# A change to a kernel

A Trainium2 kernel in Tile. Each change is traced through the code before it is run; then its result is given, and at the end why.

## The inputs

From the reference program:

~~~python
D_MODEL = 1024
BATCH = 1
SEQ = 256
DEPTH = 2
MIX_WIDTH = D_MODEL
NSA_WIDTH = MIX_WIDTH // 2
MLSTM_WIDTH = MIX_WIDTH - NSA_WIDTH
NSA_HEADS = 8
NSA_KV_HEADS = 2
NSA_HEAD_DIM = NSA_WIDTH // NSA_HEADS
NSA_BRANCHES = 3
CMP_LEN = 32
CMP_STRIDE = 16
CMP_HIDDEN = 128
SEL_BLOCK = 64
SEL_TOP = 16
WINDOW = 512
Q_BLOCK = 128
FORCE_BONUS = 1e4
NEG_INF = -1e30
MLSTM_HEADS = 4
MLSTM_HEAD_DIM = MLSTM_WIDTH // MLSTM_HEADS
MLSTM_CHUNK = 64
CONV_WIDTH = 4
D_FF = 2816
N_EXPERTS = 8
TOP_K = 2
D_FF_EXPERT = 3584
MOE_BLOCK = 256
EPS = 1e-6
N_DENSE_LAYERS = (DEPTH + 1) // 2
N_MOE_LAYERS = DEPTH // 2
NSA_KV_COLS = 2 * NSA_BRANCHES * NSA_KV_HEADS * NSA_HEAD_DIM
IN_SIZES = (NSA_WIDTH, NSA_KV_COLS, NSA_HEADS * NSA_BRANCHES, 2 * MLSTM_WIDTH, MLSTM_WIDTH, MLSTM_WIDTH, MLSTM_HEADS, MLSTM_HEADS)
IN_COLS = sum(IN_SIZES)
kernel_name = 'hybrid_nsa_mlstm_moe_block'
~~~

The reference program's inputs, by name, type and shape:

~~~text
x: float32 [1, 256, 1024]
c: float32 [1, 1024]
ada_w: float32 [2, 1024, 6144]
ada_b: float32 [2, 6144]
norm_mix_g: float32 [2, 1024]
norm_ffn_g: float32 [2, 1024]
w_in: float32 [2, 1024, 3360]
b_in: float32 [2, 3360]
cmp_pe: float32 [2, 2, 32, 64]
cmp_w1: float32 [2, 2, 2048, 128]
cmp_w2: float32 [2, 2, 128, 64]
conv_w: float32 [2, 4, 1024]
conv_b: float32 [2, 1024]
mlstm_norm_g: float32 [2, 512]
w_out: float32 [2, 1024, 1024]
ffn_w_gate: float32 [1, 1024, 2816]
ffn_w_up: float32 [1, 1024, 2816]
ffn_w_down: float32 [1, 2816, 1024]
router_w: float32 [1, 1024, 8]
moe_w_gate: float32 [1, 8, 1024, 3584]
moe_w_up: float32 [1, 8, 1024, 3584]
moe_w_down: float32 [1, 8, 3584, 1024]
final_norm_g: float32 [1024]
~~~

## The kernel

This version passes the check below. Parts that the changes do not touch are left out, as marked.

~~~python
from contextlib import ExitStack
import numpy as np
import concourse.bass as bass
import concourse.tile as tile
from concourse import mybir
from concourse._compat import with_exitstack
FT = mybir.dt.float32
FR = mybir.dt.float32r
I32 = mybir.dt.int32
U32 = mybir.dt.uint32
AF = mybir.ActivationFunctionType
OP = mybir.AluOpType
# ... lines 13 to 17 left out
KC = 8
# ... lines 19 to 31 left out
def block_kernel(ctx, tc, x, cols, rows, ada_w, w_in, cmp_w1, cmp_w2, w_out,
# ... lines 33 to 35 left out
    con = ctx.enter_context(tc.tile_pool(name="con", bufs=1))
    wp = ctx.enter_context(tc.tile_pool(name="wp", bufs=1))
    sm = ctx.enter_context(tc.tile_pool(name="sm", bufs=2))
    pp = ctx.enter_context(tc.tile_pool(name="pp", bufs=1, space=PSUM))
    def bank(tag, bufs):
        return pp.tile([128, 512], FT, name=tag, tag=tag, bufs=bufs)
# ... lines 42 to 45 left out
    def tbank():
        return bank("tr", 2)
# ... lines 48 to 63 left out
    mcp = mcs.enter_context(tc.tile_pool(name="mcp", bufs=1))
    sp = mcs.enter_context(tc.tile_pool(name="st", bufs=2))
# ... lines 66 to 80 left out
    def bias_rows():
        with tc.tile_pool(name="ini0", bufs=1) as ini:
# ... lines 83 to 94 left out
    def constants():
        gp.iota(iota_f, pattern=[[1, 128]], base=1, channel_multiplier=0,
                allow_small_or_imprecise_dtypes=True)
        with tc.tile_pool(name="ini", bufs=1) as ini:
# ... lines 99 to 135 left out
    def raw_tile(a, n):
        w = wp.tile([128, 2048], FT, name="wraw", tag="wraw", bufs=6)
# ... lines 138 to 142 left out
    class Parts:
        def __init__(self, v, a, n, where=None):
            self.v, self.a, self.n = v, a, n
            self.pool, self.tag, self.bufs = where or (wp, "w", 3)
        def new(self, name):
            w = self.pool.tile([128, 2048], FR, name=name, tag=name + self.tag, bufs=self.bufs)
# ... lines 149 to 157 left out
        def both(self):
            return self.hi().lo()
# ... lines 160 to 165 left out
    def ada(l, i, row=None, tag="acc", on_pe=None):
        box = {}
        def tile_step(k2):
            if k2 == 0:
                box["acc"] = con.tile([128, D], FT, name="acc", tag=tag, bufs=1)
# ... lines 171 to 185 left out
        def close():
            if row is None:
                box["ps"] = [tbank(), tbank()]
# ... lines 189 to 192 left out
            box["ps"] = [tbank(), tbank()]
# ... lines 194 to 197 left out
        def end():
# ... lines 199 to 201 left out
            g[l, i] = con.tile([128, D], FT, name="grow", tag="grow", bufs=1)
# ... lines 203 to 216 left out
    def row_of(dst, cols_, whole=None):
# ... lines 218 to 227 left out
        def total():
            for n in range(2):
                ps = tbank()
# ... lines 231 to 236 left out
    class Join:
        def __init__(self, xn, sink=None, add=None, gate=None):
            self.xn, self.sink, self.add, self.gate, self.pool = xn, sink, add, gate, None
# ... lines 240 to 248 left out
        def add_part(self, t, n):
            if self.add:
                sl = slice(n * 512, (n + 1) * 512)
                tmp = self.pool.tile([128, 512], FT, name=f"sg{n}") if self.pool else \
                    sp.tile([128, 512], FT, name="tmp")
                dve.tensor_tensor(tmp, self.add[t][n], self.gate[:, sl], op=OP.mult)
# ... lines 255 to 265 left out
        def turn(self, t, banks=None):
            self.pt = []
            for c4 in range(2):
                pt = banks[c4]() if banks else tbank()
                for c in range(4):
                    k = 4 * c4 + c
                    pe.transpose(pt[:, c * 128:(c + 1) * 128], self.xn[t][:, k * 128:(k + 1) * 128], ident)
                self.pt.append(pt)
            return self.pt
# ... lines 275 to 315 left out
    def mixer(l, hh, hl, mx, first, follow, side, between, after, early_turn):
        bcol = lambda i: col(l, C_BT + i, 1)
        make = mixer_parts(l)[2:] + follow
        ws = list(first)
# ... lines 320 to 338 left out
        en = mx.tile([128, 2, 4], FT, name="en")
# ... lines 340 to 347 left out
        def unit(p, half, ts=(0, 1)):
            g, kq = p // 2, p % 2
            c0, n, kind = GROUPS[g]
            w = ws[p]
# ... lines 352 to 390 left out
        def gates_b():
            lf = st["lf"]
            ps = tbank()
# ... lines 394 to 398 left out
        def decays(h2):
            ps = tbank()
# ... lines 401 to 435 left out
        def evac_conv():
            st["xq"] = []
            for b, ps in enumerate(blocks()):
                xq = mx.tile([128, S + 3], FT, name="xq", bufs=4)
# ... lines 440 to 463 left out
        def squeeze(i):
            ps = tbank()
# ... lines 466 to 471 left out
        def squeezed():
            ps = tbank()
# ... lines 474 to 476 left out
            for i in range(2):
# ... lines 478 to 485 left out
                st["hid", i] = hx, he, hs
        def spread_a(i):
            hx, he, hs = st["hid", i]
            dve.scalar_tensor_tensor(hs[:, :, 0:15], he, 1.0, hx, op0=OP.add, op1=OP.mult)
            if i:
                st["rep"] = sp.tile([128, 2, 4, 16], FT, name="rep", bufs=1)
                dve.tensor_copy(st["rep"], hs[:, :, None, :].to_broadcast([128, 2, 4, 16]))
        def spread_b(i):
            hx, he, hs = st["hid", i]
            ps2 = tbank()
# ... lines 496 to 503 left out
            vr = sp.tile([128, 64], FT, name="vr", bufs=1)
# ... lines 505 to 508 left out
        def pooled_a():
            ps = tbank()
# ... lines 511 to 527 left out
        def pooled_c():
            ps = tbank()
# ... lines 530 to 548 left out
        def peaks(i):
            j = i // 2
            mxv = sp.tile([128, 2, 2], FT, name="mxv")
            sbs = [mx.tile([128, 384], FT, name="sb", bufs=4) for s in range(2)]
# ... lines 553 to 579 left out
        def turn(i):
            sbs, _ = st["sb", i]
            pa, pb = tbank(), tbank()
            for t in range(2):
                for s in range(2):
                    pe.transpose(pa[:, s * 256 + t * 128:s * 256 + (t + 1) * 128],
                                 sbs[s][:, 128 * t:128 * t + 128], ident)
            for s in range(2):
                pe.transpose(pb[:, s * 128:(s + 1) * 128], sbs[s][:, 256:384], ident)
            st["pt", i] = pa, pb
# ... lines 590 to 629 left out
        def flip(hd):
            ps = tbank()
            for o in range(3):
                pe.transpose(ps[:, o * 128:(o + 1) * 128], dm[hd][:, o * 128:(o + 1) * 128], ident)
            stt = mx.tile([128, 384], FT, name="sb", bufs=4)
# ... lines 635 to 645 left out
        def denom():
            dve.tensor_tensor(en, ga, mt, op=OP.add)
            act.activation(en, en, AF.Exp, scale=-1.0)
            dve.scalar_tensor_tensor(rs, rs, -1.0, rs, op0=OP.mult, op1=OP.max)
            dve.tensor_tensor(rs, rs, en, op=OP.max)
# ... lines 651 to 664 left out
        def heads_turn():
            st["y"].append([mx.tile([128, 4, S], FR, name="ym", tag=tag) for tag in ("vm", "om")])
            st["hp"] = []
            for h2 in range(2):
                pv = tbank().rearrange("p (h s) -> p h s", h=2)
# ... lines 670 to 682 left out
        def out_unit(k2, ts):
            yh, yl = st["y"][k2 // 2]
            w = ws[NU + k2]
# ... lines 686 to 711 left out
        for p in range(NU):
# ... lines 713 to 716 left out
            ws.append(make.pop(0)())
            i, im = p - 4, p - 5
            if p == 2:
                ws[3].lo()
# ... lines 721 to 725 left out
            if 0 <= im < 8:
                turn(im)
# ... lines 728 to 758 left out
            if p not in (0, 2):
                ws[p + 1].lo()
            ws[p + 2].hi()
# ... lines 762 to 784 left out
        def piece(p):
            ws.append(make.pop(0)())
# ... lines 787 to 791 left out
        ws[p + 1].lo()
        heads(0)
        heads(1)
        ws[p + 2].hi()
# ... lines 796 to 798 left out
        ws[p + 3].hi()
        ws[p + 2].lo()
        if early_turn:
# ... lines 802 to 804 left out
            ws[p + 3].lo()
# ... lines 806 to 812 left out
            ws[p + 4].hi()
            out_unit(2, (1,))
            ws[p + 4].lo()
            join.turn(0)
            ws[p + 5].hi()
            out_unit(3, (1,))
            join.hand(0, alone=True)
        else:
# ... lines 821 to 824 left out
            ws[p + 3].lo()
            out_unit(2, (0,))
            piece(p + 2)
            ws[p + 4].hi()
# ... lines 829 to 833 left out
            ws[p + 5].hi()
            out_unit(3, (1,))
        return join, ws[NU + 4:]
# ... lines 837 to 843 left out
    def dense_ffn(hh, hl, pool, first, follow, side, between, after):
        nch = FF0 // 256
        ys = [[ybank(0), ybank(1)], [sbank(), sbank()]]
        sg, us, ds = [None] * 2, {}, {}
# ... lines 848 to 856 left out
        def gu_out(t, ps):
            sg[t] = pool.tile([128, 256], FT, name="sg", bufs=4)
            act.activation(sg[t], ps[:, 0:256], AF.Silu)
            dve.tensor_tensor(sg[t], sg[t], ps[:, 256:512], op=OP.mult)
# ... lines 861 to 866 left out
        def ahead(c):
            if c == 0:
                p0 = gu_mm(0)
                between()
                gu_out(0, p0)
                a0 = next_part(1, 0).both()
            else:
                a0 = next_part(c + 1, 0).both()
                p0 = gu_mm(0)
                gu_out(0, p0)
# ... lines 877 to 879 left out
            gu_out(1, p1)
# ... lines 881 to 884 left out
            st["g"] = [a0, next_part(c + 1, 1).both()]
        def turn(c):
            for t in range(2):
                ps = tbank()
                for b in range(2):
                    pe.transpose(ps[:, b * 128:(b + 1) * 128], sg[t][:, b * 128:(b + 1) * 128], ident)
                us[c, t] = pool.tile([128, 2, 256], FR, name="us", bufs=4)
                act.copy(us[c, t][:, 0], ps[:, 0:256])
                dve.tensor_tensor(us[c, t][:, 1], ps[:, 0:256], us[c, t][:, 0].bitcast(FT), op=OP.subtract)
        def down_part(c):
            ds[c] = Parts(load(rows_of(ffn_d[0], c * 256, 2, 0, D), 2, D), 2, D, (pool, "d", 2)).both()
# ... lines 896 to 904 left out
        for c in range(nch):
            turn(c)
# ... lines 907 to 940 left out
    def route(mp, join, hT, pre):
# ... lines 942 to 954 left out
        join.turn(0)
# ... lines 956 to 961 left out
        join.turn(1)
# ... lines 963 to 965 left out
        v8 = mp.tile([128, 2, 8], FT, name="v8")
        i8 = mp.tile([128, 2, 8], U32, name="i8")
# ... lines 968 to 971 left out
        idf = mp.tile([128, 2, 8], FT, name="idf")
        dve.tensor_scalar(idf, i8, 1.0, None, op0=OP.add)
        four = [128, 2, 2, NE]
        oh = mp.tile(four, FT, name="oh")
        dve.tensor_tensor(oh, iota_f[:, None, None, 0:8].to_broadcast(four),
                          idf[:, :, 0:2, None].to_broadcast(four), op=OP.is_equal)
        routed = mp.tile([128, 2, NE], FT, name="routed")
# ... lines 979 to 985 left out
        ew = mp.tile([128, 2, 2], FT, name="ew")
        sw = mp.tile([128, 2], FT, name="sw")
# ... lines 988 to 991 left out
        total = mp.tile([128, NE], FT, name="total")
# ... lines 993 to 1011 left out
    def moe_gu(e, c, kq):
        gu_count[0] += 1
        where = (hold["pool"], "x", 1) if gu_count[0] % 4 == 0 else None
        return Parts(load_gu(moe_g[0, e], moe_u[0, e], c, kq), 4, 512, where)
    def moe_d1(e, c, where=None):
        return Parts(load(rows_of(moe_d[0, e], c * 256, 2, 0, D), 2, D), 2, D, where or (hold["pool"], "d", 1))
    def moe(mp, pre, h2, pos, comb, cnt, twice, shares):
        g2r = mp.tile([128, D], FT, name="g2r")
        gs = [bank(f"g{i}", 1) for i in range(2)]
        sgs = [mp.tile([128, 512], FT, name=f"sg{i}") for i in range(2)]
        uss = [mp.tile([128, 2, 2, 128], FR, name=f"us{i}") for i in range(2)]
        oht = mp.tile([128, 2, 128], FT, name="oht")
        wohs = [mp.tile([128, 2, 128], FT, name=f"woh{i}") for i in range(2)] + [oht]
        sels = [mp.tile([128, 128], FT, name=f"sel{i}") for i in range(3)]
        wts = [mp.tile([128, S], FT, name=f"wt{i}") for i in range(3)]
        io = mp.tile([128, 128], FT, name="io")
        engs = [EN.PE, EN.Activation, EN.DVE]
        nch = FFE // 256
        xs = [mp.tile([128, KC, 2, 128], FR, name="x0", tag="x0"),
              con.tile([128, KC, 2, 128], FR, name="x2", tag="hl"),
              mp.tile([128, KC, 2, 128], FR, name="x1", tag="x1")]
        class Slots:
            def __init__(self, e, blk):
                self.e, self.blk = e, blk
                at = 2 if blk else e % 2
                self.x, self.sel, self.wt, self.woh = xs[at], sels[at], wts[at], wohs[at]
                self.g, self.sg, self.us = gs[blk], sgs[blk], uss[blk]
            def begin(self):
                if self.blk:
                    self.yo = con.tile([128, D], FT, name="yo", tag=("grow", "xn0")[self.e % 2])
                elif self.e % 2:
                    self.ys = [sbank(), sbank()]
                else:
                    self.ys = [ybank(0), ybank(1)]
            def line(self):
                e, blk = self.e, self.blk
                dve.scalar_tensor_tensor(io, up64, twice[:, blk, e:e + 1], iota_f, op0=OP.mult, op1=OP.add)
                if not blk:
                    return pos[:, :, e]
                pb = sm.tile([128, 2], FT, name="pb")
                dve.tensor_scalar(pb, pos[:, :, e], -128.0, None, op0=OP.add)
                return pb
            def places(self):
                pb = self.line()
                for t in range(2):
                    dve.tensor_scalar(oht[:, t], io, pb[:, t:t + 1], None, op0=OP.is_equal)
            def sums(self):
                pr = sm.tile([128, 1], FT, name="pr")
                dve.scalar_tensor_tensor(pr, prow[:, 1:2], twice[:, self.blk, self.e:self.e + 1], prow[:, 0:1],
                                         op0=OP.mult, op1=OP.add)
                dve.tensor_scalar(self.sel, io, pr, None, op0=OP.is_equal)
            def weighted(self):
                pb = self.line()
                for t in range(2):
                    dve.tensor_scalar(self.woh[:, t], io, pb[:, t:t + 1], comb[:, t, self.e:self.e + 1],
                                      op0=OP.is_equal, op1=OP.mult)
            def gather_mm(self, c4):
                pv = tbank().rearrange("p (c s) -> p c s", c=4)
                for c in range(4):
                    k = slice((4 * c4 + c) * 128, (4 * c4 + c + 1) * 128)
                    for t in range(2):
                        pe.matmul(pv[:, c], h2[:, t, k], oht[:, t], start=t == 0, stop=t == 1)
                return pv
            def gather_out(self, c4, pv):
                sl = slice(4 * c4, 4 * c4 + 4)
                act.copy(self.x[:, sl, 0], pv)
                dve.tensor_tensor(self.x[:, sl, 1], pv, self.x[:, sl, 0].bitcast(FT), op=OP.subtract)
            def weights(self):
                ps = tbank()
                for t in range(2):
                    pe.transpose(ps[:, t * 128:(t + 1) * 128], self.woh[:, t], ident)
                act.copy(self.wt, ps[:, :S])
            def gather(self):
                self.places()
                self.sums()
                pvs = [self.gather_mm(c4) for c4 in range(2)]
                for c4 in range(2):
                    self.gather_out(c4, pvs[c4])
            def gu_mm(self, half, ws):
                for kc in range(KC):
                    w = ws[kc // 4]
                    wh, wl = w.wh[:, kc % 4], w.wl[:, kc % 4]
                    x = self.x[:, kc]
                    if half:
                        xm = x.rearrange("p z s -> p (z s)")[:, 64:192]
                        pe.matmul(self.g, xm, wh, start=kc == 0, stop=False)
                        pe.matmul(self.g, xm, wl, start=False, stop=kc == KC - 1)
                    else:
                        mm3(self.g, x[:, 0], x[:, 1], wh, wl, kc == 0, kc == KC - 1)
# ... lines 1101 to 1112 stand in the diff
                hv = self.hid.rearrange("p (b s) -> p b s", b=2)
                act.copy(self.us[:, :, 0], hv)
                dve.tensor_tensor(self.us[:, :, 1], hv, self.us[:, :, 0].bitcast(FT), op=OP.subtract)
            def down_mm(self, half, wd, first, last):
                wh, wl = wd.wh, wd.wl
                for b in range(2):
                    u = self.us[:, b]
                    for i in range(2):
                        nn = slice(i * 512, (i + 1) * 512)
                        f, l = first and b == 0, last and b == 1
                        if half:
                            um = u.rearrange("p z s -> p (z s)")[:, 64:192]
                            pe.matmul(self.ys[i], um, wh[:, b, nn], start=f, stop=False)
                            pe.matmul(self.ys[i], um, wl[:, b, nn], start=False, stop=l)
                        else:
                            mm3(self.ys[i], u[:, 0], u[:, 1], wh[:, b, nn], wl[:, b, nn], f, l)
            def collect(self, first):
                for n in range(2):
                    nn = slice(n * 512, (n + 1) * 512)
                    if first:
                        dve.tensor_copy(self.yo[:, nn], self.ys[n])
                    else:
                        dve.tensor_tensor(self.yo[:, nn], self.yo[:, nn], self.ys[n], op=OP.add)
            def take(self):
                if not self.blk:
                    self.yo = con.tile([128, D], FT, name="yo", tag="acc")
                for n in range(2):
                    nn = slice(n * 512, (n + 1) * 512)
                    dve.tensor_tensor(self.yo[:, nn], self.yo[:, nn] if self.blk else self.ys[n], g2r[:, nn], op=OP.mult)
            def scatter_mm(self, t, n):
                ps = tbank()
                pe.matmul(ps, self.wt[:, t * 128:(t + 1) * 128], self.yo[:, n * 512:(n + 1) * 512],
                          start=True, stop=True)
                return ps
            def scatter_add(self, t, n, ps):
                nn = slice(n * 512, (n + 1) * 512)
                dve.tensor_tensor(xt[:, t, nn], xt[:, t, nn], ps, op=OP.add)
            def piece(self, q):
                self.scatter_add(q // 2, q % 2, self.scatter_mm(q // 2, q % 2))
        n_of, first_of, second_of, both_of = {}, {}, {}, {}
        def count(i, most=S):
            return nc.values_load(cnt[0:1, i:i + 1], engines=engs, min_val=0, max_val=most)
        def begin(p):
            for e in (2 * p, 2 * p + 1):
                n_of[e] = count(e)
                first_of.setdefault(e, Slots(e, 0))
                second_of[e] = Slots(e, 1)
            both_of[p] = count(NE + p)
        def on_pe(n, at, body):
            with tc.If(n > at) as cmp:
                body(False)
            with cmp.Else():
                body(True)
        def up(e, ws):
            n, s0, s1 = n_of[e], first_of[e], second_of[e]
            with tc.If(n > 64) as cmp:
                s0.gu_mm(False, ws)
                with tc.If(n > 128):
                    on_pe(n, 192, lambda half: s1.gu_mm(half, ws))
            with cmp.Else():
                s0.gu_mm(True, ws)
        def down(e, c, wd):
            n, s0, s1 = n_of[e], first_of[e], second_of[e]
            with tc.If(n > 64) as cmp:
                s0.down_mm(False, wd, c == 0, c == nch - 1)
                with tc.If(n > 128):
                    s1.ys = [tbank(), tbank()]
                    on_pe(n, 192, lambda half: s1.down_mm(half, wd, True, True))
                    s1.collect(c == 0)
            with cmp.Else():
                s0.down_mm(True, wd, c == 0, c == nch - 1)
        def late(e):
            s1 = second_of[e]
            with tc.If(n_of[e] > 128):
                s1.weighted()
                s1.weights()
                s1.take()
                for q in range(4):
                    s1.piece(q)
        ws = pre[0:2]
        first = first_of[0] = Slots(0, 0)
        first.places()
        pv = first.gather_mm(0)
        pre[1].lo()
        pre[3].hi()
        first.gather_out(0, pv)
        pv = first.gather_mm(1)
        pre[2].lo()
        shares()
        first.sums()
        first.weighted()
        first.gather_out(1, pv)
        pre[3].lo()
        begin(0)
        with tc.If(n_of[0] > 128):
            second_of[0].gather()
        up(0, ws)
        first_of[1].places()
        pre[4].both()
        seq = [(2 * p + i, c) for p in range(NE // 2) for c in range(nch) for i in range(2)]
        pieces, takes, gathers, seconds, lates, ready, prepare = {}, {}, {}, {}, {}, {}, {}
        for p in range(NE // 2):
            k = 2 * nch * p
            a, b = 2 * p, 2 * p + 1
            end = k + 2 * nch
            gathers[k - 2 if p else -1] = a
            gathers[k - 1 if p else 0] = b
            prepare[k - 3] = a
            prepare[k - 2 if p else -1] = b
            ready[k - 1 if p else -1] = a
            ready[k if p else 0] = b
            seconds[k - 1] = a
            seconds[k] = b
            takes[end - 1] = a
            takes[end + 1] = b
            if p + 1 < NE // 2:
                lates[end], lates[end + 1] = a, b
                spots = [(a, end - 1), (a, end - 1), (a, end), (a, end),
                         (b, end + 1), (b, end + 2), (b, end + 3), (b, end + 4)]
            else:
                spots = [(a, end - 1)] * 4
            for q, (e, at) in enumerate(spots):
                pieces.setdefault(at, []).append((e, q % 4))
        for k, (e, c) in enumerate(seq):
            more = k + 1 < len(seq)
            en, cn = seq[k + 1] if more else (None, None)
            n, s0, s1 = n_of[e], first_of[e], second_of[e]
# ... lines 1240 to 1256 stand in the diff
                ws[1] = moe_gu(en, cn, 1).both()
# ... lines 1258 to 1279 stand in the diff
                if cn == 0:
                    with tc.If(n_of[en] > 128):
                        second_of[en].gather()
                up(en, ws)
            down(e, c, wd)
            if k == 12:
                for f in row_of(g2r, adc[:, 1, G2], "acc"):
                    f()
            if k in ready:
                r = first_of[ready[k]]
                r.line()
                r.sums()
                r.weighted()
            if c == nch - 3 and e % 2 and e + 1 < NE:
                begin(e // 2 + 1)
            if k in prepare:
                first_of[prepare[k]].places()
        fg = raw_tile(1, D)[:, 0]
        for f in row_of(fg, ct[:, C_FIN:C_FIN + 8], "acc"):
            f()
        last = NE - 1
        late(last - 1)
        late(last)
        s0.take()
        xn = con.tile([128, 2, D], FT, name="xn", tag="hh")
        fin = [Final(t, fg, xn) for t in range(2)]
        for t in range(2):
            for n in range(2):
                s0.scatter_add(t, n, s0.scatter_mm(t, n))
                fin[t].total(n)
            if t == 0:
                fin[0].scale()
        fin[0].give()
        fin[1].scale()
        fin[1].give()
    hold = {}
    def spread_over(mods, tiles, close, end):
        side = {}
        for m, mod in enumerate(mods):
            steps = ada(*mod, tag=("acc", "xn0")[m % 2])
            at = tiles[4 * m:4 * m + 4]
            for f, q in zip(steps, at + [close(at[3]), end(at[3])]):
                side.setdefault(q, []).append(f)
        return side
    def before(q):
        return q + 1, "mid"
    def joiner(gate, mod=None):
        def make(add):
            join = Join([con.tile([128, D], FT, name="xn", tag=tag) for tag in ("xn0", "acc")], None, add, g[gate])
            if mod:
                join.h = h_tiles()
                join.sink = to_h(*mod, *join.h)
            return join
        return make
    def rest(join):
        return lambda: (join.turn(1), join.hand(1))
    def pairs(f, *a):
        return [lambda kq=kq: f(*a, kq) for kq in range(2)]
    order = tc.manual_schedule(engines={EN.PE, EN.Activation, EN.DVE})
    order.__enter__()
    constants()
    for k, f in enumerate(ada(0, SC1)):
        f()
        if k == 2:
            bias_rows()
    nc.sync.dma_start(xt, x.rearrange("(t p) d -> p t d", p=128))
    hh, hl = h_tiles()
    with tc.tile_pool(name="n0", bufs=1) as n0:
        j0 = Join([n0.tile([128, D], FT, name=f"xn{t}") for t in range(2)], to_h(0, SH1, SC1, hh, hl))
        for t in range(2):
            j0.norm(t)
        turned = [j0.turn(0, [lambda: ybank(0), lambda: ybank(1)]), j0.turn(1, [sbank, sbank])]
    shift = ada(0, SH1, on_pe=1)
    for f in shift[:-1]:
        f()
    first = [mk() for mk in mixer_parts(0)[0:2]]
    first[0].both()
    shift[-1]()
    first[1].hi()
    j0.hand(0, turned[0])
    first[1].lo()
    with tc.tile_pool(name="m0", bufs=1) as mx:
# ... lines 1362 to 1366 left out
    with tc.tile_pool(name="ff", bufs=1) as ff:
# ... lines 1368 to 1371 left out
    j2.turn(0)
# ... lines 1373 to 1377 left out
    with tc.tile_pool(name="m1", bufs=1) as mx:
# ... lines 1379 to 1386 left out
        j3, pre = mixer(1, *j2.h, mx, first, pairs(moe_gu, 0, 0), side, rest(j2), joiner((1, G1)), False)
    pre.append(moe_gu(1, 0, 0))
    order.__exit__(None, None, None)
    mcs.close()
    with tc.tile_pool(name="mp", bufs=1) as mp:
        hold["pool"] = j3.pool = mp
        with tc.manual_schedule(engines={EN.PE, EN.Activation, EN.DVE}):
            hT = mp.tile([128, KC, S], FT, name="hT", tag="x1")
# ... lines 1395 to 1397 left out
            routing = route(mp, j3, hT, pre)
            pre.append(moe_gu(1, 0, 1))
            pre.append(moe_d1(0, 0))
            moe(mp, pre, *routing)
def _layout(inputs):
# ... lines 1403 to 1413 left out
    parts = []
    for l in range(2):
        ab = f["ada_b"][l].reshape(6, 1024)
        parts += [colz(f["norm_mix_g"][l]), colz(f["norm_ffn_g"][l])]
        parts += [colz(ab[i]) for i in range(6)]
        parts += [colz(f["b_in"][l][t_part])]
        parts += [colz(f["conv_w"][l, i]) for i in range(4)]
        parts += [colz(f["conv_b"][l]), colz(f["mlstm_norm_g"][l])]
        parts += [colz(f["cmp_pe"][l, i].reshape(-1)) for i in range(2)]
    parts += [colz(f["c"][0]), colz(f["final_norm_g"])]
# ... lines 1424 to 1432 left out
    return {
        "x": f["x"].reshape(256, 1024),
        "cols": np.concatenate(parts, axis=1),
# ... lines 1436 to 1466 left out
~~~

## The check

Each version is built for the chip and then run in the instruction-level simulator with its race detector on. The run must end, and the outputs must be finite and agree with the reference within bounds. A version can fail by a data race, a semaphore race, a deadlock, NaN or inf, wrong values, a read of memory that it has not written, or a refusal by the build. The simulator fills memory that was never written with NaN and refuses most reads of bytes that still belong to an earlier tile. Tile gives a tile its slot at its first write; tiles of one tag take their slots in the order in which the code first writes them, while other ready work may be reordered; a deadlock over slots is found when the kernel is built.

## Change 1, to the kernel above

~~~diff
--- before.py
+++ after.py
@@ -1101,12 +1101,11 @@
             def gu_out(self):
                 act.copy(self.sg, self.g)
             def turn(self):
-                self.tp = tbank()
                 for b in range(4):
                     sl = slice(b * 128, (b + 1) * 128)
                     pe.matmul(self.tp[:, sl], self.sg[:, sl], self.sel, start=True, stop=True)
             def gate(self):
-                self.hid = mp.tile([128, 256], FT, name="hid", bufs=1)
+                self.hid = self.sg[:, 0:256]
                 act.activation(self.hid, self.tp[:, 0:256], AF.Silu)
                 dve.tensor_tensor(self.hid, self.hid, self.tp[:, 256:512], op=OP.mult)
             def parts(self):
@@ -1240,17 +1239,26 @@
             if c == 0:
                 s0.begin()
                 s1.begin()
+            def turns():
+                s0.tp = tbank()
+                s0.turn()
+                with tc.If(n > 128):
+                    s1.gu_out()
+                    s1.tp = s1.g
+                    s1.turn()
             ws = [None, None]
             if k == 0:
                 ws = pre[2:4]
             elif more:
-                ws[0] = moe_gu(en, cn, 0).both()
+                ws[0] = moe_gu(en, cn, 0)
             s0.gu_out()
+            if more and k:
+                ws[0].both()
             comes = first_of[gathers[k]] if k in gathers else None
             if comes:
                 pvs = [comes.gather_mm(c4) for c4 in range(2)]
             else:
-                s0.turn()
+                turns()
             if k in takes:
                 first_of[takes[k]].take()
             if more and not ws[1]:
@@ -1258,22 +1266,20 @@
             if comes:
                 for c4 in range(2):
                     comes.gather_out(c4, pvs[c4])
-                s0.turn()
+                turns()
             s0.gate()
+            with tc.If(n > 128):
+                s1.gate()
+                s1.parts()
+                if more and cn:
+                    with tc.If(both_of[e // 2] > 128):
+                        second_of[en].gather()
             wd = moe_d1(e, c).both() if k else pre[4]
             s0.parts()
             if c == 4:
                 s0.weights()
             for who, q in pieces.get(k, []):
                 first_of[who].piece(q)
-            with tc.If(n > 128):
-                s1.gu_out()
-                s1.turn()
-                s1.gate()
-                s1.parts()
-                if more and cn:
-                    with tc.If(both_of[e // 2] > 128):
-                        second_of[en].gather()
             if k in lates:
                 late(lates[k])
             if more:
~~~

### Trace

1. The diff, hunk by hunk.
- Hunk 1a: `self.tp = tbank()` leaves `turn`; the caller now sets `tp`.
- Hunk 1b: `self.hid` is no longer a tile of tag `hid` (bufs=1) but the view `self.sg[:, 0:256]` of `sg0` or `sg1`.
- Hunk 2a: new `turns()`: `s0.tp = tbank()` (tag `tr`, 2 slots), `s0.turn()`, then an `If(n > 128)` with `s1.gu_out()`, `s1.tp = s1.g` (bank `g1`), `s1.turn()`.
- Hunk 2b: `ws[0].both()` moves after `s0.gu_out()`, under `if more and k`.
- Hunk 3: `s1.gate()`, `s1.parts()` and the nested `second_of[en].gather()` move ahead of `moe_d1`, `s0.parts()`, `s0.weights()` and the pieces.

2. `ws[0]` by trip. At k=0, `ws = pre[2:4]` and `more and k` is false; `pre[2].lo()`, `pre[3].hi()` and `pre[3].lo()` are issued before the loop, and the handling is untouched. At k=1..110, `moe_gu(en, cn, 0)` builds the `Parts` and `.both()` runs after `s0.gu_out()`, before `up(en, ws)`. At k=111 (`len(seq)` = 4·14·2 = 112), `more` is false and `ws[0]` stays None, unused. The `gu_count` sequence is the same, since `moe_gu` is still called in the same order. No `Parts` tile of the same tag is created between the old and new positions: `gu_out` is one `act.copy`. Slot order for `w` and `x` tags holds.

3. `hid` as a view of `sg`. Trip for s0: `gu_out` writes `sg0[128,512]` from `g0`; `turn` reads `sg0[:, b*128:(b+1)*128]` for b=0..3 as the stationary operand and writes `tp`. `gate` then writes `sg0[:, 0:256]` with Silu of `tp[:, 0:256]`. Can the activation overwrite `sg0` columns 0:256 while matmuls b=0,1 still read them? The activation reads `tp[:, 0:256]`, the output of exactly those matmuls, so it waits for their completion; the WAR on `sg0` is also a tracked tile access. Matmuls b=2,3 read columns 256:512, which `gate` never writes. The multiply takes one SBUF input and one PSUM input, legal on VectorE. `parts` reads `hv` from those 256 columns; on the next trip `gu_out` rewrites all of `sg0`, after `s0.parts()` in code order, a tracked WAR on a persistent tile. s0 and s1 use `sgs[0]` and `sgs[1]`, so `s1.gate()` between `s0.gate()` and `s0.parts()` does not touch s0's `hid`. With the old single `hid` slot that interleave would have needed two live tiles; the view removes the need.

4. `s1.tp = s1.g`. `g1` holds the accumulated gate/up output of `s1.gu_mm` from the preceding `up`. `s1.gu_out()` copies it to `sg1`, then four matmuls with `start=True, stop=True` write `g1[:, 0:128]` up to `g1[:, 384:512]`. Each matmul reads `sg1`, written by that copy, so no PE write meets the ScalarE read of the bank. Does each `start=True` harm the columns of the earlier three? The Trainium skill, "PSUM — Partial Sum Buffer", states that the flag clears only the written-bits over the bank and leaves the data, and each of the four overwrites its own columns; nothing accumulates afterwards. Is an accumulation group on `g1` open at that time? `gu_mm` closes with `stop=kc == KC - 1` inside the prior `up`, and the next `s1.gu_mm` comes in `up(en, ws)` later in the trip, after `s1.gate()` has read `g1`, opening with `start=kc == 0`. `gs[1]` is shared by all second slots, but between `s1.turn()` and `s1.gate()` no writer of `g1` appears in the code. Both Ifs test the same `n > 128`, so `gate` runs only when `turn` ran. Values match the old path.

5. `tr` slots, plain trip (k=1, no `comes`... k=0 has `gathers[0]`, taken in step 6). `s0.tp` takes slot A outside the If and stays live across the first If, which allocates no `tr` tile. `take()` at k=27 uses `con` tag `acc` and no `tr`. `s0.gate()` is the last reader of `s0.tp`. The second If may run `gather()`, which needs two `tr` banks: `pvs` holds both before `gather_out`. `s0.tp` has its last access in code before that If, so both slots can be released ahead of it. Then `weights()` (c=4) and each `piece` take a bank and release it after one reader. No tile waits on a reader written later than its own first write.

6. `tr` slots, `comes` trip (k=0, 26, 27, 54, 55, 82, 83). `pvs` takes A and B, both `gather_out` calls read them, then `turns()` takes a slot freed by `gather_out(0)`. The new If comes after, needing none. A cycle would require `s1.turn()` to draw a third `tr` tile while `s0.tp` is live; `s1.tp = s1.g` is the line that avoids it.

7. The moved nested gather. It writes `io`, `oht`, `sels[2]`, `xs[2]`. It now precedes `s0.parts()`, `s0.weights()` and the pieces. `weights` for s0 reads `wohs[0]` or `wohs[1]` and writes `wts[0/1]`, not `oht`. Pieces read `wt` and `yo`. `sels[2]` is rewritten for `en` after `s1.turn()` for `e` has read it in the first If: order kept. `xs[2]` was last read by the previous `up`. Is `oht` for `comes` spoiled? `places()` runs at the end of trip k−1 through `prepare` (k−3 for a, k−2 for b, one trip before the gather), for k=0 before the loop, and `comes.gather_mm` runs at the top of the trip, before the nested gather, as before. `late` at `lates[k]` still follows.

8. `s1.parts()` before `wd`. It writes `uss[1]`, last read by `s1.down_mm` in the previous trip's `down`, and read next in this trip's `down`. `uss[0]` is separate. `moe_d1(...).both()` tag `d` with bufs=1 waits on the previous `down`, which lies earlier in code than the new If.

9. Engine neighbours. ScalarE order on a plain trip becomes `s0.gu_out`, the casts of `ws[0]` (bodies left out), `s1.gu_out`, the casts of `ws[1]`, Silu s0, Silu s1, copies. Every instruction depends only on instructions written before it under the manual schedule. The removed If carried no hand-written waits; Tile regenerates them. An extra If per trip reuses the loaded value `n_of[e]`. SBUF shrinks by the 1 KiB `hid` tile; PSUM is unchanged.

10. Weighing. No step found a certain fault. The riskiest new access is the PE rewrite of `g1` by `s1.turn()` with its reader in a separate If; it is closed by `act.copy(self.sg, self.g)` feeding those matmuls and by `s1.gate()` preceding the next `up`. Next is `s0.tp` living across an If, closed by `s0.gate()` before the gather's two banks. Residual risk lies in slot release around If blocks and dependency tracking across them. The forecast is a pass.

Verdict before the run: it passes the check (chance of passing: 80 in 100).

### Result

The version passed the check.

## Why change 1 passed

A near version deadlocked:

~~~text
DeadlockException: Deadlock detected!
Tile tr_5603 (needed by I-5594, BassTileConditionalBlock from kernel.py::1275) is waiting for a slot of tag 'tr' (without tag= or offset=, a tile's tag is its name) of pool 'pp' (bufs=2); only 1 of that tag's slots is held (by tr_5573), but this control-flow block can't start until as many are free as its body uses.
If the tiles on a line above must be live at the same time, raise bufs= for their tag or give some of them another tag.
  line 1469, in kernel: with _tile.TileContext(nc) as tc:
~~~

From that version to this one:

~~~diff
--- before.py
+++ after.py
@@ -1243,7 +1243,7 @@
                 s0.tp = tbank()
                 s0.turn()
-                s1.tp = tbank()
                 with tc.If(n > 128):
                     s1.gu_out()
+                    s1.tp = s1.g
                     s1.turn()
             ws = [None, None]
~~~

The tight place is tag `tr` (`bank("tr", 2)`) at the moved `second_of[en].gather()`, whose `pvs` holds two banks at once. The rule comes from the message: this control-flow block can't start until as many slots of the tag are free as its body uses.

In the near version `s1.tp = tbank()` stands outside the `tc.If(n > 128)` of `turns()`, and its last reader, `s1.gate()`, sits inside the later If that encloses the gather. That tile, tr_5573 since the repair takes no other tile off the tag, still holds one slot when I-5594, at line 1275, which by the hunk headers is `tc.If(both_of[e // 2] > 128)`, needs two; tr_5603 is likely one of `pvs`. The tile is likely released only when the enclosing If ends. This first arises at k=1, since `cn` is 0 at k=0.

`s1.tp = s1.g` moves that output to bank `g1`. The only `tr` tile that `turns()` still draws is `s0.tp`, last read by `s0.gate()` before the If, so both slots are free. In the original kernel the bank was drawn in `turn` and read by `gate` inside one If, ahead of the gather.

Reusing `g1` is sound: the matmuls read `sg`, which `act.copy(self.sg, self.g)` writes, and `s1.gate()` precedes the next `up`. The Trainium skill, "PSUM — Partial Sum Buffer", says the start flag clears bits, not data. The chip: not run.

The trace in hindsight. Step 5 decided it: the gather needs two `tr` banks, and `s0.tp` is last read before that If. Step 4 closed the reuse of `g1`. Step 5 also names the `take()` at k=27 under its plain trips, but k=27 is a `comes` trip, as step 6 lists; its point about `tr` is unaffected.

Step 6 credits the right line by a false mechanism: "draw a third `tr` tile while `s0.tp` is live". Once `pvs` is read, `s1.tp` would be the second live tile and fits in two slots; the near version's deadlock arises later, likely at the gather's If with `s1.tp` held.

Steps 2 and 9 rested on left-out bodies of `hi` and `lo`. The pass settles step 10's doubt on slot release for the build, and on tracking across Ifs only for the branches that the simulated inputs took, which are not shown.

To carry over. When a tile's writer and last reader are split across `tc.If` blocks, count at the entry of each block, nested ones included, the slots of its tag still held by tiles that the body does not use against the number, at most `bufs`, that the body uses.
